# A change to a kernel

A Trainium2 kernel in Tile. Each change is traced through the code before it is run; then its result is given, and at the end why.

## The inputs

From the reference program:

~~~python
D_MODEL = 1024
BATCH = 1
SEQ = 128
DEPTH = 2
DEC_BATCH = 1
DEC_SEQ = 512
PAST_LEN = 256
GRID_W = 64
N_AB = (DEPTH + 1) // 2
N_C = DEPTH // 2
D_FF = 4 * D_MODEL
EPS = 1e-6
ROPE_BASE = 10000.0
Q_BLOCK = 128
H_A = 4
DK_A = D_MODEL // 16
DV_A = D_MODEL // 8
GK_RANK = 16
GATE_NORM = 16.0
GLA_CHUNK = 64
H_B = 8
KV_B = 2
G_B = H_B // KV_B
D_B = 64
WINDOW = 128
WIN_BLOCK = 128
AB_SPLITS = (H_A * DK_A, H_A * DK_A, H_A * DV_A, H_A * DV_A, 2 * GK_RANK, H_B * D_B, KV_B * D_B, KV_B * D_B)
AB_IN = 2 * H_A * DK_A + 2 * H_A * DV_A + 2 * GK_RANK + H_B * D_B + 2 * KV_B * D_B
MIX_AB = H_A * DV_A + H_B * D_B
H_C = 16
NOPE_C = 64
ROPE_C = 32
V_C = 64
Q_LORA = 384
KV_LORA = 256
DOWN_C = Q_LORA + KV_LORA + ROPE_C
kernel_name = 'bidir_hybrid_gla_swa_mla_dit_step'
~~~

The reference program's inputs, by name, type and shape:

~~~text
x_prompt: float32 [1, 128, 1024]
x_sample: float32 [1, 512, 1024]
state_gla_fwd: float32 [1, 1, 4, 64, 128]
state_gla_bwd: float32 [1, 1, 4, 64, 128]
cache_swa_k: float32 [1, 1, 256, 2, 64]
cache_swa_v: float32 [1, 1, 256, 2, 64]
cache_mla_ckv: float32 [1, 1, 256, 256]
cache_mla_kr: float32 [1, 1, 256, 32]
c: float32 [1, 1024]
c_ctx: float32 [1024]
w_mod: float32 [2, 1024, 6144]
b_mod: float32 [2, 6144]
g_norm: float32 [2, 4, 1024]
w_ff1: float32 [2, 1024, 4096]
w_ff2: float32 [2, 4096, 1024]
w_in_ab: float32 [1, 1024, 2336]
w_gk_f: float32 [1, 16, 256]
b_gk_f: float32 [1, 256]
w_gk_b: float32 [1, 16, 256]
b_gk_b: float32 [1, 256]
g_gla: float32 [1, 128]
swa_sink: float32 [1, 8]
w_out_ab: float32 [1, 1024, 1024]
w_mla_down: float32 [1, 1024, 672]
g_mla_q: float32 [1, 384]
g_mla_kv: float32 [1, 256]
w_mla_uq: float32 [1, 384, 1536]
w_mla_ukv: float32 [1, 256, 2048]
w_mla_o: float32 [1, 1024, 1024]
~~~

## The kernel

This version passes the check below. Parts that the changes do not touch are left out, as marked.

~~~python
import math
from contextlib import ExitStack
from itertools import chain
import numpy as np
import concourse.bass as bass
import concourse.tile as tile
from concourse import mybir
from concourse._compat import with_exitstack
F32 = mybir.dt.float32
R = mybir.dt.float32r
U8 = mybir.dt.uint8
BF = mybir.dt.bfloat16
ACTF = mybir.ActivationFunctionType
# ... lines 14 to 16 left out
P = 128
D = 1024
KD = 8
NS = 4
NT = 5
T = 640
DFF = 4096
EPS = 1e-6
HA = 4
HB = 8
HC = 16
CTX = 256
NEG = -1.0e30
LEVELS = (128, 64, 32, 16, 8, 4, 2)
# ... lines 31 to 38 stand in the diff
MODP = 500
PVP = 150
OA = 2
QR = 1
EARLY = ((0, 0),)
EV = (0,)
MLA_PLAN = dict(kc=1.5, uq=0.3, half=0.3, gen=-0.38, ghi=0.18, glo=0.62, glate=0.81, max=0.46, exp=1.08, div=1.11, tr=1.34,
                hi=1.56, lo=2.41, pv=3.11, of=0.29, oadd=0.39, olate=0.41, uw=1.19, small=0.92, last=0.51)
def shape_constants():
# ... lines 48 to 55 left out
    for n, b in enumerate(LEVELS):
        same = (i[:, None] // b) == (i[None, :] // b)
# ... lines 58 to 67 left out
    def angles(nf):
        inv = (np.float32(10000.0) ** (-np.arange(nf, dtype=np.float32) / np.float32(nf))).astype(np.float32)
# ... lines 70 to 78 left out
    for r0 in range(0, P, 16):
        ax = r0 // 16 % 2
        for hf in range(2):
            r = slice(r0 + hf * 8, r0 + hf * 8 + 8)
            tab[r, 0] = cs[:, ax].T
            tab[r, 1] = (sn if hf else -sn)[:, ax].T
# ... lines 85 to 87 left out
def kernel_body(ctx: ExitStack, tc: tile.TileContext, I, O, dbg=None, stop=None):
    nc = tc.nc
    v, s, g, pe, sy = nc.vector, nc.scalar, nc.gpsimd, nc.tensor, nc.sync
    const = ctx.enter_context(tc.tile_pool(name="const", bufs=1))
    ring = ctx.enter_context(tc.tile_pool(name="ring", bufs=12))
    rawp = ctx.enter_context(tc.tile_pool(name="rawp", bufs=3))
    hp = ctx.enter_context(tc.tile_pool(name="hp", bufs=1))
    small = ctx.enter_context(tc.tile_pool(name="small", bufs=8))
    dram = ctx.enter_context(tc.tile_pool(name="dram", bufs=1, space=bass.MemoryType.DRAM))
    Hh = hp.tile([P, KD, T], R, name="Hh")
    Hl = hp.tile([P, KD, T], R, name="Hl")
    ident = const.tile([P, P], F32, name="ident")
    sy.dma_start(out=ident, in_=I["k_ident"])
# ... lines 101 to 103 left out
    gdr = dram.tile([2, 2, 2, D], F32, name="gdr")
    xdr = [dram.tile([NT, P, D], F32, name=f"xdr{i}") for i in range(3)]
# ... lines 106 to 109 left out
    def f32(ap):
        return ap.bitcast(F32)
    def gpair(out, in0, in1, op):
        g.tensor_tensor(out=out, in0=in0, in1=in1, op=op)
    def split(hi, lo, src, sub=v.tensor_tensor):
        s.copy(out=hi, in_=src)
        sub(out=lo, in0=src, in1=f32(hi), op=ALU.subtract)
    def mm3(out, a, b, first, last):
        (ah, al), (bh, bl) = a, b
        pe.matmul(out, lhsT=ah, rhs=bh, start=first, stop=False)
        pe.matmul(out, lhsT=ah, rhs=bl, start=False, stop=False)
        pe.matmul(out, lhsT=al, rhs=bh, start=False, stop=last)
    def wtile(shape, dmas, alloc=None):
        n = int(np.prod(shape[1:]))
        raw = rawp.tile([P, 1024], F32, tag="raw", name="raw")
        hi, lo = (alloc() if alloc else ring.tile([P, 1024], R, tag="w", name="wt") for _ in range(2))
        def view(t):
            ap = t[:, 0:n]
            if len(shape) == 3:
                ap = ap.rearrange("p (a b) -> p a b", b=shape[2])
            return ap
        dmas(view(raw))
        split(hi[:, 0:n], lo[:, 0:n], raw[:, 0:n])
        return view(hi), view(lo)
# ... lines 134 to 148 left out
        sy.dma_start(out=gn[0:64], in_=I["g_norm"].rearrange("l i (k p) -> (l i k) p", p=P))
        sy.dma_start(out=gn[64:80], in_=I["b_mod"][0, 0:2 * D].rearrange("(k p) -> k p", p=P))
        cr = sp.tile([16, P], F32, name="cr")
        sy.dma_start(out=cr[0:8], in_=I["c_ctx"].rearrange("(k p) -> k p", p=P))
        sy.dma_start(out=cr[8:16], in_=I["c"].rearrange("o (k p) -> (o k) p", p=P))
# ... lines 154 to 158 left out
        ps = pp.tile([P, 512], F32, tag="md", name="ps")
# ... lines 160 to 175 left out
    def mod_part(l, parts, ps, bank, mr, gr, halved=False):
# ... lines 177 to 218 left out
    def mod_steps(l, parts, rp, pp, tag, ps):
        halved = len(parts) == 1
        w = I["w_mod"][l]
        for x in range(KD // 2 if halved else KD):
            raw = rp.tile([P, 2, 1024], F32, tag="mraw", name="mraw", bufs=2)
# ... lines 224 to 234 left out
        xn = rawp.tile([P, D], F32, tag="raw", name="xn")
        mod_part(l, parts, ps, lambda name: pp.tile([P, 512], F32, tag=tag, name=name), xn[:, 0:512], xn[:, 512:1024], halved)
    def mod_visits(l, parts, np_, pp):
        def bank(name):
            return pp.tile([P, 512], F32, tag="md", name=name)
        def raws(what):
            out = []
            for tag, (k, p) in zip(("xt", "xn", "hf", "mx"), what):
                raw = np_.tile([P, D], F32, tag=tag, name="mraw", bufs=2)
# ... lines 244 to 246 left out
        ps = bank("psmod")
# ... lines 248 to 259 left out
            xs = np_.tile([P, D], F32, tag="mx", name="mh", bufs=2)
            v.tensor_copy(out=xs[0:64, 0:512], in_=ps[64:128])
            v.tensor_tensor(out=ps[0:64], in0=ps[0:64], in1=xs[0:64, 0:512], op=ALU.add)
        xn = np_.tile([P, D], F32, tag="mx", name="mp", bufs=2)
        mod_part(l, parts, ps, bank, xn[:, 0:512], xn[:, 512:1024])
        yield
    def rstd_of(src, n, np_):
        junk = np_.tile([P, n], BF, tag="junk", name="junk", bufs=1)
# ... lines 268 to 273 left out
    def load_x(i, t, np_, xbufs=2):
        xt = np_.tile([P, D], F32, tag="xt", name="xt", bufs=xbufs)
        sy.dma_start(out=xt, in_=xsrc(i, t))
        return xt
    def pre(l, half, t, xt, np_, pp):
        q = 1 if t < NS else 0
        rs = rstd_of(xt, D, np_)
        xn = np_.tile([P, D], F32, tag="xn", name="xn", bufs=2)
        v.tensor_scalar_mul(xn, xt, rs)
        ps = [pp.tile([P, 4, P], F32, tag="h", name="pst") for _ in range(2)]
        for k in range(KD):
            pe.transpose(ps[k // 4][:, k % 4, :], xn[:, k * P:(k + 1) * P], ident)
        f = np_.tile([P, KD, P], F32, tag="hf", name="hf", bufs=2)
        G, S = gmod[l, half], mod[l]
        for k in range(KD):
            if k >= 4:
                s.activation(out=f[:, k, :], in_=ps[1][:, k - 4, :], func=ACTF.Identity,
                             scale=G[:, k, q:q + 1], bias=S[:, 3 * half, k, q:q + 1])
            else:
                v.tensor_scalar(f[:, k, :], ps[0][:, k, :], G[:, k, q:q + 1], S[:, 3 * half, k, q:q + 1],
                                op0=ALU.mult, op1=ALU.add)
        ts = slice(t * P, (t + 1) * P)
        for a in (0, 4):
            s.copy(out=Hh[:, a:a + 4, ts], in_=f[:, a:a + 4])
        gpair(Hl[:, 0:4, ts], f[:, 0:4], f32(Hh[:, 0:4, ts]), ALU.subtract)
        v.tensor_tensor(out=Hl[:, 4:8, ts], in0=f[:, 4:8], in1=f32(Hh[:, 4:8, ts]), op=ALU.subtract)
    def start(sp, pp):
# ... lines 301 to 307 left out
        def load_mod(c):
            k0, k1 = spans[c]
            n = (k1 - k0) * P
            raw = sp.tile([P, 2, KD, 256], F32, tag="mraw", name="mraw", bufs=3)
# ... lines 312 to 315 left out
        def load_a(k):
# ... lines 317 to 319 left out
            hi, lo = wtile([P, 2, 288], dm)
            return [(hi[:, i, :], lo[:, i, :]) for i in range(2)]
        mraw = [load_mod(0)]
        for t, xt in enumerate(xts):
# ... lines 324 to 326 left out
                ps = pp.tile([P, 512], F32, tag="st", name="pst")
# ... lines 328 to 336 left out
        pa = [pp.tile([P, 512], F32, tag="st", name="pa") for _ in range(NT)]
        pf = [pp.tile([P, 512], F32, tag="st", name="pf") for _ in range(2)]
# ... lines 339 to 367 left out
        for c in range(5):
            if c < 4:
                condition(c + 1)
            for k in range(*spans[c]):
                for t in range(NT):
                    ts = slice(t * P, (t + 1) * P)
# ... lines 374 to 380 left out
    def post(l, w, t, src, gate, i, np_):
        q = 1 if t < NS else 0
        xt = load_x(i, t, np_)
        rs = rstd_of(src, D, np_)
        v.scalar_tensor_tensor(out=src, in0=src, scalar=rs, in1=gate[:, q, :], op0=ALU.mult, op1=ALU.mult)
        (gpair if t < NS else v.tensor_tensor)(out=xt, in0=xt, in1=src, op=ALU.add)
        sy.dma_start(out=xdst(i + 1, t), in_=xt)
        return xt
    def load_gate(l, w, np_):
        gt = np_.tile([P, 2, D], F32, tag="gate", name="gate", bufs=1)
        for q in range(2):
            sy.dma_start(out=gt[:, q, :], in_=gdr[l, w, q].partition_broadcast(P))
        return gt
    def tok_steps(w_tiles, ncol, consume, pp, groups=((0, 1), (2, 3), (4,)), tag="mm"):
        for grp in groups:
            pss = [pp.tile([P, 512], F32, tag=tag, name="pst") for _ in grp]
            for k in range(KD):
                for t, ps in zip(grp, pss):
                    ts = slice(t * P, (t + 1) * P)
                    mm3(ps[:, 0:ncol], (Hh[:, k, ts], Hl[:, k, ts]), w_tiles[k], k == 0, k == KD - 1)
            for t, ps in zip(grp, pss):
                consume(t, ps[:, 0:ncol])
            yield
    def tok_groups(*a, **kw):
        for _ in tok_steps(*a, **kw):
            pass
    def w_tok(w, c0, n, per=2, alloc=None):
        out = []
        for k in range(0, KD, per):
            hi, lo = wtile([P, per, n], lambda r, k=k: sy.dma_start(out=r, in_=rows(w, k, per)[:, :, c0:c0 + n]),
                           alloc)
            out += [(hi[:, i, :], lo[:, i, :]) for i in range(per)]
        return out
    def w_feat(w, c0):
        return wtile([P, KD, P], lambda r: sy.dma_start(out=r, in_=rows(w, 0, KD)[:, :, c0:c0 + P]))
    def feat_mm(wt, consume, pp, parts=(0, 1), TG=TG):
        hi, lo = wt
        for a in parts:
            c0, c1 = TG[a]
            ps = pp.tile([P, 512], F32, tag="mm", name="psf")
            for k in range(KD):
                mm3(ps[:, 0:c1 - c0], (hi[:, k, :], lo[:, k, :]), (Hh[:, k, c0:c1], Hl[:, k, c0:c1]), k == 0, k == KD - 1)
            consume(a, c0, c1, ps[:, 0:c1 - c0])
    def hid_tile(np_):
        return np_.tile([P, 2, T], R, tag="hid", name="hid", bufs=6)
    def out_weights(load, ks, alloc=None):
        wt = {}
        for k in ks:
            for n in range(2):
                hi, lo = wtile([P, 2, 512], lambda r: load(r, k, n), alloc if k == 6 else None)
                for i in range(2):
                    wt[k + i, n] = hi[:, i, :], lo[:, i, :]
        return wt
    def out_ahead(load, pp, acc, ts):
        wt = out_weights(load, (0, 2))
        for t in ts:
            for n in range(2):
                ps = pp.tile([P, 512], F32, tag="mm", name="pso")
                for k in range(4):
                    mm3(ps, (Hh[:, k, t * P:(t + 1) * P], Hl[:, k, t * P:(t + 1) * P]), wt[k, n], k == 0, k == 3)
                s.copy(out=acc[t][:, n * 512:(n + 1) * 512], in_=ps)
        return wt
    def out_proj(l, load, np_, pp, gate, accs, ahead=None):
        def alloc():
            return hid_tile(np_).rearrange("p a b -> p (a b)")
        begun = ()
        if ahead:
            wt, begun = ahead
        else:
            wt = out_weights(load, (0, 2))
        wt.update(out_weights(load, (4, 6), alloc))
        for t in range(NT):
            ts = slice(t * P, (t + 1) * P)
            pss = [pp.tile([P, 512], F32, tag="mm", name="pso") for _ in range(2)]
            k0 = 4 if t in begun else 0
            for k in range(k0, KD):
                for n in range(2):
                    mm3(pss[n], (Hh[:, k, ts], Hl[:, k, ts]), wt[k, n], k == k0, k == KD - 1)
            acc = begun[t] if k0 else accs(t)
            for n in range(2):
                c = slice(n * 512, n * 512 + 512)
                if k0:
                    v.tensor_tensor(out=acc[:, c], in0=pss[n], in1=acc[:, c], op=ALU.add)
                else:
# ... lines 465 to 531 stand in the diff
            v.tensor_tensor(out=lo, in0=x, in1=f32(hi), op=ALU.subtract)
        def squares_of(ps, x, hi, lo):
            s.activation(out=x, in_=ps, func=ACTF.Relu)
# ... lines 535 to 561 stand in the diff
            return raw
        def operand(src):
            o = ring.tile([P, 1024], R, tag="w", name="wo")
# ... lines 565 to 573 stand in the diff
                ps = pp.tile([P, 512], F32, tag=tag, name="psw")[:, 0:n]
                for k in range(hk):
                    mm3(ps, A[k], B[k], k == 0, k == hk - 1)
                return ps
            def add(o, ps, x):
                v.tensor_tensor(out=o, in0=ps, in1=x, op=ALU.add)
            p1 = out(operand(a11), B11, "mm")
            s.copy(out=c12, in_=p1)
            p2 = out(operand(a12), B21, "h")
            add(c11, p2, c12)
            squares(c11, h0[:, 0, t1], h0[:, 1, t1])
            v.tensor_tensor(out=sm, in0=a21, in1=a22, op=ALU.add)
            v.tensor_tensor(out=a21, in0=a11, in1=a21, op=ALU.subtract)
            v.tensor_tensor(out=a11, in0=sm, in1=a11, op=ALU.subtract)
            p6 = out(operand(a11), TS["T2"], "mm")
            add(c12, p6, c12)
            p7 = out(operand(a21), TS["T3"], "h")
            add(c21, p7, c12)
            p5 = out(operand(sm), TS["T1"], "mm")
            add(c22, p5, c21)
            squares(c22, h1[:, 0, t2], h1[:, 1, t2])
            add(c12, p5, c12)
            v.tensor_tensor(out=a12, in0=a12, in1=a11, op=ALU.subtract)
            p3 = out(operand(a12), B22, "h")
            add(c12, p3, c12)
            squares(c12, h0[:, 0, t2], h0[:, 1, t2])
# ... lines 600 to 620 stand in the diff
            if e < last:
                for c in range(2):
                    ns = slice(c * 512, (c + 1) * 512)
                    wt = {}
                    for k in range(0, nf, 2):
# ... lines 626 to 632 stand in the diff
                        if e == 0:
# ... lines 634 to 639 stand in the diff
                for t in range(NT):
                    pss = [pp.tile([P, 512], F32, tag="mm", name="ps2") for _ in range(2)]
                    for k in range(nf):
                        for c in range(2):
                            ns = slice(c * 512, (c + 1) * 512)
                            mm3(pss[c], lhs(k, t), (wts[k][0][:, ns], wts[k][1][:, ns]), k == 0, k == nf - 1)
# ... lines 646 to 652 stand in the diff
        nl = len(LEVELS)
        gmask = ap.tile([P, nl, P], U8, name="gmask")
        diag2 = ap.tile([P, P], F32, name="diag2")
        gmf = rawp.tile([P, nl + 1, P], F32, tag="raw", name="raw")
        sy.dma_start(out=gmf, in_=I["k_gmask"])
        g.tensor_copy(out=gmask, in_=gmf[:, 0:nl])
        g.tensor_copy(out=diag2, in_=gmf[:, nl])
        x0 = f32(ring.tile([P, 1024], R, tag="w", name="x0"))
        x1 = f32(ring.tile([P, 1024], R, tag="w", name="x1"))
        tri = x0[:, 0:256].rearrange("p (d n) -> p d n", d=2)
        sy.dma_start(out=tri, in_=I["k_tri"])
        rope = bp.tile([P, NS, 2, 2, 16], F32, name="rope")
        sy.dma_start(out=rope, in_=I["k_rope_b"])
        wgk = x0[0:33, 256:768]
        g.memset(wgk, 0.0)
        sy.dma_start(out=wgk[0:16, 0:256], in_=I["w_gk_f"][0])
        sy.dma_start(out=wgk[16:32, 256:512], in_=I["w_gk_b"][0])
        sy.dma_start(out=wgk[32:33, 0:256], in_=I["b_gk_f"])
        sy.dma_start(out=wgk[32:33, 256:512], in_=I["b_gk_b"])
# ... lines 672 to 675 left out
        sy.dma_start(out=S_f[0], in_=I["state_gla_fwd"][0, 0].rearrange("(p r) d e -> (r d) p e", r=2))
        sy.dma_start(out=S_b[3], in_=I["state_gla_bwd"][0, 0].rearrange("(p r) d e -> (r d) p e", r=2))
        gcol = ap.tile([P, 1], F32, name="gcol")
        sy.dma_start(out=gcol, in_=I["g_gla"].rearrange("o e -> e o"))
        kr = bp.tile([P, 7, P], F32, name="kr")
        vt = bp.tile([P, 7, P], F32, name="vt")
        sy.dma_start(out=kr[:, 5:7, :], in_=I["cache_swa_k"][0, 0].rearrange("(t p) h d -> p t (h d)", p=P))
        sy.dma_start(out=vt[:, 5:7, :], in_=I["cache_swa_v"][0, 0].rearrange("(t p) h d -> p t (h d)", p=P))
        bT = ap.tile([P, 2, 2, T], F32, name="bT")
        def rope_tok(out, src, t, nh, tmp_pool):
            xv = src.rearrange("p (h a f j) -> p h a f j", h=nh, a=2, f=2)
            ov = out.rearrange("p (h a f j) -> p h a f j", h=nh, a=2, f=2)
            tmp = tmp_pool.tile([P, 2, nh, 2, 16], F32, tag=f"rt{nh}", name="rt", bufs=1)
            def tab(i):
                return rope[:, t, i].unsqueeze(1).to_broadcast([P, nh, 2, 16])
            for f in range(2):
                v.tensor_tensor(out=ov[:, :, :, f, :], in0=xv[:, :, :, f, :], in1=tab(0), op=ALU.mult)
                v.tensor_tensor(out=tmp[:, f], in0=xv[:, :, :, 1 - f, :], in1=tab(1), op=ALU.mult)
            v.tensor_tensor(out=ov[:, :, :, 0, :], in0=ov[:, :, :, 0, :], in1=tmp[:, 0], op=ALU.subtract)
            v.tensor_tensor(out=ov[:, :, :, 1, :], in0=ov[:, :, :, 1, :], in1=tmp[:, 1], op=ALU.add)
        los = {}
        def use_a(t, ps):
# ... lines 698 to 701 left out
            else:
                s.copy(out=kr[:, t, :], in_=ps[:, 0:128])
                sy.dma_start(out=O["new_cache_swa_k"][0, 0].rearrange("s h d -> s (h d)"), in_=kr[:, t, :])
            s.copy(out=vt[:, t, :], in_=ps[:, 128:256])
# ... lines 706 to 708 left out
        def lows(pp):
# ... lines 710 to 712 left out
            for t in range(NT):
                src = pt[32 * t:32 * t + 32, 0:P] if t < NS else pt[0:32, P:2 * P]
                v.tensor_copy(out=loT[0:32, t * P:(t + 1) * P], in_=src)
        def decays(t, pp):
            pz = pp.tile([P, 512], F32, tag="gm", name="psz")
            pe.matmul(pz, lhsT=loT[:, t * P:(t + 1) * P], rhs=wgk, start=True, stop=True)
            x = f32(ring.tile([P, 1024], R, tag="w", name="ld"))
            lds[t], e = x[:, 0:512], x[:, 512:1024]
            s.activation(out=e, in_=pz, func=ACTF.Abs)
            s.activation(out=e, in_=e, func=ACTF.Exp, scale=-1.0)
            s.activation(out=e, in_=e, func=ACTF.Ln, bias=1.0)
            v.scalar_tensor_tensor(out=lds[t], in0=pz, scalar=0.0, in1=e, op0=ALU.min, op1=ALU.subtract)
        def sums(t, pp):
            ts = slice(t * P, (t + 1) * P)
# ... lines 727 to 731 left out
            s.activation(out=bT[:, :, :, ts], in_=pb.rearrange("p (d q n) -> p d q n", d=2, q=2), func=ACTF.Copy, scale=1.0 / 16.0)
# ... lines 733 to 751 left out
        def use_b(a, c0, c1, ps, f=0):
# ... lines 753 to 758 left out
        for (c0, c1), ps in zip(TG, pf):
# ... lines 760 to 773 left out
    def gla_levels(A, p, pp, ap):
        qT, kT, bT, gmask = (A[n] for n in ("qT", "kT", "bT", "gmask"))
        AT = A["AT", p]
        def scores(Q, K, use):
            for n0, n1 in ((0, 4), (4, 5)):
                ps = pp.tile([P, 2, 4, P], F32, tag="w2", name="psA")
                for n in range(n0, n1):
                    for r in range(2):
                        rs, ts = slice(r * 64, r * 64 + 64), slice(n * P, (n + 1) * P)
# ... lines 783 to 789 left out
        for li, B in enumerate(LEVELS):
# ... lines 791 to 797 left out
            rb = bb[:, :, 1, 0:1].to_broadcast([P, nb, h])
# ... lines 799 to 808 left out
    def gla_states(A, p, pp, ap):
# ... lines 810 to 823 left out
        for d in range(2):
            ns = ((0, 1, 2, NS), (3, 2, 1, NS))[d]
# ... lines 826 to 835 left out
            for i, n in enumerate(ns):
                st = ap.tile([P, P], F32, tag="st", name="st", bufs=12) if i < 3 else ap.tile([P, P], F32, tag="stp", name="stp", bufs=2)
# ... lines 838 to 846 left out
    def gla_out(A, p, pp, ap):
# ... lines 848 to 852 left out
        for n0, nn in ((0, NS), (NS, 1)):
            bank = [pp.tile([P, 512], F32, tag="mm", name="pso") for _ in range(2 if nn > 1 else 1)]
# ... lines 855 to 861 left out
            for n in range(n0, min(n0 + nn, NS)):
                ts = slice(n * P, (n + 1) * P)
# ... lines 864 to 923 left out
        for _, _, fn, a in sorted(plan, key=lambda x: x[:2]):
            fn(*a)
    def swa_keys(A, pp, ap):
        kr = A["kr"]
        raw = rawp.tile([P, 1024], F32, tag="raw", name="raw")
        bandf = raw[:, 0:256].rearrange("p (a n) -> p a n", a=2)
        sy.dma_start(out=bandf, in_=I["k_band"])
# ... lines 931 to 935 left out
        sy.dma_start(out=sink, in_=I["swa_sink"][0].partition_broadcast(P))
        kh = [ring.tile([P, 1024], R, tag="w", name="kh")[:, 0:7 * P] for _ in range(2)]
        kl = [ring.tile([P, 1024], R, tag="w", name="kl")[:, 0:7 * P] for _ in range(2)]
        ps = pp.tile([P, KD, P], F32, tag="w2", name="psk")
# ... lines 940 to 948 left out
    def swa(A, pp, sp, ap, side):
# ... lines 950 to 960 left out
        bank = pp.tile([P, 512], F32, tag="mm", name="psov")
        qs, Ps, PTs, Ss, outs = {}, {}, {}, {}, {}
        def queries(t):
            ps = pp.tile([P, 8, P], F32, tag="w2", name="psq")[:, 0:4]
# ... lines 965 to 973 left out
        def scores(t, h):
# ... lines 975 to 977 left out
            ps = pp.tile([P, 1024], F32, tag="w2", name="pss")
            s.copy(out=ps[:, n:n + 1], in_=sink[:, h:h + 1])
            for o, k0, w in segs:
# ... lines 981 to 983 left out
                for i, (mo, mi) in enumerate(ms):
                    pe.matmul(ps[:, mo:mo + P], lhsT=idr, rhs=band[:, mi], start=False, stop=i == len(ms) - 1)
            Ss[t, h] = ps, n
        def soft_max(t, h):
            ps, n = Ss[t, h]
            st = small.tile([P, 2], F32, tag="sm", name="sm")
            v.tensor_reduce(out=st[:, 0:1], in_=ps[:, 0:n + 1], axis=AX.X, op=ALU.max, negate=True)
            Ss[t, h] = ps, n, st
        def soft_exp(t, h):
            ps, n, st = Ss[t, h]
            if h % 4 == 0:
                if (t, h // 4) in EARLY:
                    Ps[t, h // 4] = [f32(ring.tile([P, 1024], R, tag="w", name="Pr")) for _ in range(4)]
# ... lines 997 to 999 left out
            s.activation(out=Ps[t, h // 4][h % 4][:, 0:n + 1], in_=ps[:, 0:n + 1], func=ACTF.Exp, bias=st[:, 0:1], accum_out=st[:, 1:2])
        def soft_div(t, h):
            _, n, st = Ss.pop((t, h))
            p = Ps[t, h // 4][h % 4][:, 0:n]
            v.reciprocal(st[:, 1:2], st[:, 1:2])
            g.tensor_scalar(p, p, st[:, 1:2], 1.0, op0=ALU.mult, op1=ALU.mult)
        def trans(t, kv, b):
            if (t, kv) not in PTs and (t, kv) in EARLY:
                r = [f32(ring.tile([P, 1024], R, tag="w", name="PTr")) for _ in range(2)]
                PTs[t, kv] = [r[i // 2][:, i % 2 * 512:i % 2 * 512 + 512] for i in range(4)]
            elif (t, kv) not in PTs:
# ... lines 1011 to 1016 left out
            (s.copy if b % 2 else v.tensor_copy)(out=PTs[t, kv][b], in_=pt)
        def values(t):
            vidx = list(enumerate(tile_plan(t)[1]))[::-1]
            outs[t] = bank
            with tc.high_priority(offset=PVP):
                for i, (b, vi) in enumerate(vidx):
# ... lines 1023 to 1025 left out
        def store(t):
            ts = slice(t * P, (t + 1) * P)
            split(Hh[:, 4:8, ts], Hl[:, 4:8, ts], outs[t].rearrange("p (j n) -> p j n", j=4))
        plan, W, clock = [], SWA_PLAN, 0.0
        def at(time, fn, *a):
            plan.append((time, len(plan), fn, a))
        for t in range(NT):
# ... lines 1033 to 1049 left out
            at(max(done, clock + w * W["out"]), store, t)
        for i in range(20):
            at(W["mod"] + i * W["side"], next, side, None)
        for _, _, fn, a in sorted(plan, key=lambda x: x[:2]):
            fn(*a)
    def load_w_out(r, k, n):
        w = I["w_out_ab"][0]
        if k < 4:
            sy.dma_start(out=r, in_=rows(w, k, 2)[:, :, n * 512:(n + 1) * 512])
        else:
            for q in range(2):
                r0 = 512 + q * 256 + (k - 4) * 64
                sy.dma_start(out=r[q * 64:q * 64 + 64],
                             in_=w[r0:r0 + 128, n * 512:(n + 1) * 512].rearrange("(k p) n -> p k n", p=64))
# ... lines 1064 to 1070 stand in the diff
        ps = pp.tile([P, 512], F32, tag="mm", name="psg")
        pe.transpose(ps[:, 0:5], gq, ident[0:5, 0:5])
        v.tensor_scalar_mul(gqT[:, 0:3], ps[:, 0:3], 2.0)
        v.tensor_scalar_mul(gqT[:, 3:5], ps[:, 3:5], 16.0)
        gk = mp.tile([P, 256], F32, name="gk")
        sy.dma_start(out=gk, in_=I["g_mla_kv"][0].partition_broadcast(P))
        cc = mp.tile([P, 2, 288], F32, name="cc")
        sy.dma_start(out=cc[:, :, 0:256], in_=I["cache_mla_ckv"][0, 0].rearrange("(t p) n -> p t n", p=P))
        sy.dma_start(out=cc[:, :, 256:288], in_=I["cache_mla_kr"][0, 0].rearrange("(t p) n -> p t n", p=P))
        return rope_k, gqT, gk, cc
    def mla_down(cq, ck, Kb, pp, mp, wp, consts, early):
        rope_k, gqT, gk, cc = consts
        w = I["w_mla_down"][0]
        def keys(j, src, scaled, kro):
            ks = slice(j * P, (j + 1) * P)
# ... lines 1086 to 1089 left out
            f = mp.tile([P, 3, P], F32, tag="cf", name="cf", bufs=2)
# ... lines 1091 to 1095 left out
            split(ck[:, 0, :, ks], ck[:, 1, :, ks], f[:, 0:2])
            for i in range(2):
                s.copy(out=Kb[i][64:96, 0, ks], in_=pt[0:32, 256:384])
                v.tensor_tensor(out=Kb[i][64:96, 1, ks], in0=pt[0:32, 256:384], in1=f32(Kb[i][64:96, 0, ks]), op=ALU.subtract)
        for j in range(2):
            keys(j, cc[:, j, 0:256], False, cc[:, j, 256:288])
        w1 = w_tok(w, 0, 512)
        w2 = w_tok(w, 512, 160, per=4, alloc=lambda: wp.tile([P, 640], R, tag="wd", name="wd", bufs=4))
        items = early(pp, "mm", mp)
# ... lines 1105 to 1109 left out
        for t in range(NT):
            ts = slice(t * P, (t + 1) * P)
            pa = pp.tile([P, 512], F32, tag="mm", name="psa")
            pb = pp.tile([P, 512], F32, tag="mm", name="psb")
            for k in range(KD):
                a = (Hh[:, k, ts], Hl[:, k, ts])
                mm3(pa, a, w1[k], k == 0, k == KD - 1)
                mm3(pb[:, 0:160], a, w2[k], k == 0, k == KD - 1)
            c = mp.tile([P, 672], F32, tag="c", name="c", bufs=2)
            s.copy(out=c[:, 0:512], in_=pa)
            v.tensor_copy(out=c[:, 512:672], in_=pb[:, 0:160])
            rq = rstd_of(c[:, 0:384], 384, mp)
            rk = rstd_of(c[:, 384:640], 256, mp)
# ... lines 1123 to 1127 left out
            f = mp.tile([P, 3, P], F32, tag="cf", name="cf", bufs=2)
            for k in range(3):
                v.tensor_scalar_mul(f[:, k, :], pt[:, k * P:(k + 1) * P], gqT[:, k:k + 1])
            split(cq[:, 0, :, ts], cq[:, 1, :, ts], f)
            kro = c[:, 640:672]
            if t < NS:
                kt = mp.tile([P, 3, 32], F32, tag="krt", name="krt", bufs=2)
                xv = kro.rearrange("p (a f j) -> p a f j", a=2, f=2)
                ov = kt[:, 0].rearrange("p (a f j) -> p a f j", a=2, f=2)
                for f_ in range(2):
                    v.tensor_tensor(out=ov[:, :, f_], in0=xv[:, :, f_], in1=rope_k[:, t, 0], op=ALU.mult)
                    v.tensor_tensor(out=kt[:, 1 + f_, 0:16].rearrange("p (a j) -> p a j", a=2), in0=xv[:, :, 1 - f_],
                                    in1=rope_k[:, t, 1], op=ALU.mult)
                for f_, op in ((0, ALU.subtract), (1, ALU.add)):
                    v.tensor_tensor(out=ov[:, :, f_], in0=ov[:, :, f_], in1=kt[:, 1 + f_, 0:16].rearrange("p (a j) -> p a j", a=2), op=op)
                kro = kt[:, 0]
            else:
                co = mp.tile([P, 3, P], F32, tag="cf", name="co", bufs=2).rearrange("p a b -> p (a b)")[:, 0:256]
                v.scalar_tensor_tensor(out=co, in0=c[:, 384:640], scalar=16.0, in1=gk, op0=ALU.mult, op1=ALU.mult)
# ... lines 1147 to 1151 left out
    def mla_attn(cq, ck, Kb, qp):
        w_uq, w_ukv = I["w_mla_uq"][0], I["w_mla_ukv"][0]
        uq, ukv, Vt, Vr, Q, raws, bank, tabs = {}, {}, {}, {}, {}, {}, {}, {}
        pp = mp = None
# ... lines 1156 to 1159 left out
        def load_uq(h4):
            for x in range(2):
                raw = rawp.tile([P, 1024], F32, tag="raw", name="raw")
# ... lines 1163 to 1165 left out
        def split_uq(h4, rp=None):
            hi = ring.tile([P, 1024], R, tag="w", name="wh")
            lo = ring.tile([P, 1024], R, tag="w", name="wl")
# ... lines 1169 to 1178 left out
        def load_ukv(h4):
            raw = rawp.tile([P, 1024], F32, tag="raw", name="raw")
            sy.dma_start(out=raw.rearrange("p (k n) -> p k n", k=2), in_=rows(w_ukv, 0, 2)[:, :, h4 * P:(h4 + 4) * P])
            raws[h4, "kv"] = raw
        def split_ukv(h4):
            raw = raws.pop((h4, "kv"))
# ... lines 1185 to 1206 left out
        def gen_k(h0, i):
            c0, c1 = ((0, 512), (512, 896))[i]
# ... lines 1209 to 1216 left out
            def lo():
# ... lines 1218 to 1222 left out
        def gen_q(h, i):
            c0, c1, n = 320 * i, 320 * i + 320, 320
# ... lines 1225 to 1235 left out
            def lo():
# ... lines 1237 to 1248 left out
        def gen_r(h4, i, tab=None):
            c0, c1, n = 320 * i, 320 * i + 320, 320
# ... lines 1251 to 1255 left out
            _, ur = uq[h4]
# ... lines 1257 to 1272 left out
        def scores(h, t):
            k0, n = (0, 768) if t < NS else (768, P)
            ts = slice(t * P, (t + 1) * P)
            ps = pp.tile([P, 1024], F32, tag="S", name="psS")
            for x in range(1 if t < NS else 2):
                q, K = Q[h + x], Kb[(h + x) % 4]
                for c0 in range(0, n, 512):
                    c1 = min(n, c0 + 512)
# ... lines 1281 to 1283 left out
        def soft_max(h, t):
            ps = st_[h, t]
            st = small.tile([P, 2, 2], F32, tag="sm", name="sm")
# ... lines 1287 to 1293 left out
        def soft_exp(h, t):
            ps, st = st_[h, t]
# ... lines 1296 to 1299 left out
        def soft_div(h, t):
            Pm, st = st_[h, t]
# ... lines 1302 to 1357 left out
        def rest(psum, pool):
            nonlocal pp, mp
            pp, mp = psum, pool
# ... lines 1361 to 1378 left out
            for i in range(2):
                for x in range(2):
                    for c in range(2):
                        cs = slice(c * 448, c * 448 + 448)
                        at(W["kc"] + i + 0.25 * (2 * x + c), lambda i=i, x=x, cs=cs: g.tensor_scalar(
                            Kb[2 + i][64:96, x, cs], f32(Kb[i][64:96, x, cs]), 1.0, 1.0, op0=ALU.mult, op1=ALU.mult))
            for h in range(0, HC, 2):
# ... lines 1386 to 1392 left out
                for u, (hd, t) in enumerate(units):
# ... lines 1394 to 1411 left out
                    clock += 1.0 if t < NS else W["last"]
            for _, _, fn in sorted(plan, key=lambda x: x[:2]):
# ... lines 1414 to 1418 left out
                self.cm = tc.tile_pool(name="ps", bufs=1, space=PSUM, reuse_waits="tile")
# ... lines 1420 to 1424 left out
            def tile(self, shape, dt, tag, name):
                return self.p.tile(shape, dt, tag=tag, name=name, bufs=bufs[tag])
        return PP()
    def sb(name, side="left"):
        return tc.tile_pool(name=name, bufs=1, side=side, reuse_waits="tile")
    es = ctx.enter_context(ExitStack())
    ds, as_ = (ctx.enter_context(ExitStack()) for _ in range(2))
    ms, gs = ExitStack(), ExitStack()
    with pools(st=7, md=1) as ps:
# ... lines 1434 to 1438 left out
    with ms, pools(mm=2, gm=2, w2=2) as ps:
# ... lines 1440 to 1443 left out
        def acc_tile(np_, t):
            early = t < OA
            return (acp if early else np_).tile([P, D], F32, tag="acc", name="acc", bufs=OA if early else NT - OA)
        with sb("wa") as wa, sb("wp") as wp:
            pm = ps.tile([P, 512], F32, tag="mm", name="psmod")
            swa(MIX, ps, wa, wp, chain(*(mod_steps(0, parts, wp, ps, "gm", pm) for parts in ((2, 3), (4,)))))
            if stop == "swa":
                return
            begun = {t: acc_tile(None, t) for t in range(OA)}
            ahead = out_ahead(load_w_out, ps, begun, range(OA)), begun
    with pools(mm=4, h=3, md=1) as ps:
        consts = mla_consts(dk, ps)
        with sb("fp") as fp:
            accs = lambda t: acc_tile(fp, t)
            out_proj(0, load_w_out, fp, ps, load_gate(0, 0, fp), accs, ahead)
# ... lines 1459 to 1465 stand in the diff
            if stop == "ff0":
                return
        as_.close()
        mp = es.enter_context(sb("mp"))
        cq = mp.tile([P, 2, 3, T], R, name="cq")
        ck = mp.tile([P, 2, 2, 7 * P], R, name="ck")
        Kb = [mp.tile([96, 2, 7 * P], R, name=f"Kb{i}") for i in range(2)]
        early, rest = mla_attn(cq, ck, Kb, mp)
# ... lines 1474 to 1480 left out
        with sb("tp") as tp:
            rest(ps, tp)
    dump(o3h=f32(Hh), o3l=f32(Hl))
    if stop == "mla":
        return
    es.close()
    with pools(mm=4, h=3, md=1) as ps:
        with sb("fq") as fp:
            accs = lambda t: fp.tile([P, D], F32, tag="acc", name="acc", bufs=NT)
# ... lines 1490 to 1496 stand in the diff
        "w_mla_ukv", "w_mla_o"]
_OUTS = [("y_prompt", (1, 128, 1024)), ("y_sample", (1, 512, 1024)), ("new_state_gla_fwd", (1, 1, 4, 64, 128)),
         ("new_state_gla_bwd", (1, 1, 4, 64, 128)), ("new_cache_swa_k", (1, 1, 128, 2, 64)),
         ("new_cache_swa_v", (1, 1, 128, 2, 64)), ("new_cache_mla_ckv", (1, 1, 128, 256)),
         ("new_cache_mla_kr", (1, 1, 128, 32))]
def kernel(**inputs):
    import concourse.bacc as bacc
    from concourse.bass_utils import run_bass_kernel_spmd
    nc = bacc.Bacc("TRN2", target_bir_lowering=False, num_devices=1)
    arrays, I, O = {}, {}, {}
# ... lines 1507 to 1510 left out
        I[name] = nc.dram_tensor(f"in_{name}", a.shape, F32, kind="ExternalInput").ap()
# ... lines 1512 to 1516 left out
    return tuple(r.results[0][f"out_{name}"] for name, _ in _OUTS)
~~~

## The check

Each version is built for the chip and then run in the instruction-level simulator with its race detector on. The run must end, and the outputs must be finite and agree with the reference within bounds. A version can fail by a data race, a semaphore race, a deadlock, NaN or inf, wrong values, a read of memory that it has not written, or a refusal by the build. The simulator fills memory that was never written with NaN and refuses most reads of bytes that still belong to an earlier tile. Tile gives a tile its slot at its first write; tiles of one tag take their slots in the order in which the code first writes them, while other ready work may be reordered; a deadlock over slots is found when the kernel is built.

## Change 1, to the kernel above

~~~diff
--- before.py
+++ after.py
@@ -31,8 +31,10 @@
 TG = ((0, 384), (384, 640))
 GLA_PLAN = dict(lead=11.695, dec=-2.1, ddec=2.2, keys=14.702, lev=10.0, levp=30.0,
                 dlev=3.6, sta=46.82, stap=8.47, dsta=2.78, out=89.6, outp=10.27)
-FF_CUTS = (6, 4, 4, 4, 4, 4, 6)
-PAIR_CUTS = (6, 4, 4, 4, 4, 6, 4)
+FF_CUTS = (6, 4, 4, 4, 4, 6, 4)
+FF_PAIRS = (3, 1)
+RB = (5, 6)
+VISITS = {0: ((), (1, 4, 6, 9)), 1: ((0, 2, 3), (2, 5, 8)), 2: ((0, 2), (0, 4))}
 SWA_PLAN = dict(q=-1.814, max=2.03, exp=-2.022, div=1.647, tr=1.096, trb=0.72,
                 pv=9.323, out=4.445, small=1.2, mod=15.72, side=0.84)
 PTB = 6
@@ -465,67 +467,14 @@
                     (v.tensor_copy if n else s.copy)(out=acc[:, c], in_=pss[n])
             xt = post(l, 0, t, acc, gate, 2 * l, np_)
             pre(l, 1, t, xt, np_, pp)
-    def ff(l, np_, pp, gate, hpool, accs, side=iter(())):
-        w1, w2 = I["w_ff1"][l], I["w_ff2"][l]
-        acc = [accs(t) for t in range(NT)]
-        def relu2(ht):
-            def consume(a, c0, c1, ps):
-                n = c1 - c0
-                r = hpool.tile([P, 384], F32, tag="r", name="r", bufs=3)
-                s.activation(out=r[:, 0:n], in_=ps, func=ACTF.Relu)
-                s.activation(out=ht[:, 0, c0:c1], in_=r[:, 0:n], func=ACTF.Square)
-                v.tensor_tensor(out=r[:, 0:n], in0=r[:, 0:n], in1=r[:, 0:n], op=ALU.mult)
-                v.tensor_tensor(out=ht[:, 1, c0:c1], in0=r[:, 0:n], in1=f32(ht[:, 0, c0:c1]), op=ALU.subtract)
-            return consume
-        f0, last = 0, len(FF_CUTS) - 1
-        for e, nf in enumerate(FF_CUTS):
-            if e == last:
-                gt = gate()
-            hid = []
-            if e == 0:
-                wts = [w_feat(w1, f * P) for f in range(nf)]
-                hid = [hid_tile(hpool) for _ in range(nf)]
-                for a in range(2):
-                    for f in range(nf):
-                        feat_mm(wts[f], relu2(hid[f]), pp, parts=(a,), TG=((0, 256), (256, 640)))
-            else:
-                for f in range(nf):
-                    wt = w_feat(w1, (f0 + f) * P)
-                    ht = hid_tile(hpool)
-                    feat_mm(wt, relu2(ht), pp)
-                    hid.append(ht)
-                    if e < last and f % 2:
-                        next(side, None)
-            wts = [wtile([P, D], lambda r, k=k: sy.dma_start(out=r, in_=w2[(f0 + k) * P:(f0 + k + 1) * P]))
-                   for k in range(nf)]
-            for t in range(NT):
-                ts = slice(t * P, (t + 1) * P)
-                pss = [pp.tile([P, 512], F32, tag="mm", name="ps2") for _ in range(2)]
-                for k in range(nf):
-                    for n in range(2):
-                        ns = slice(n * 512, (n + 1) * 512)
-                        mm3(pss[n], (hid[k][:, 0, ts], hid[k][:, 1, ts]), (wts[k][0][:, ns], wts[k][1][:, ns]), k == 0, k == nf - 1)
-                for n in range(2):
-                    ns = slice(n * 512, (n + 1) * 512)
-                    if e == 0:
-                        s.copy(out=acc[t][:, ns], in_=pss[n])
-                    else:
-                        v.tensor_tensor(out=acc[t][:, ns], in0=pss[n], in1=acc[t][:, ns], op=ALU.add)
-                if 0 < e < last and t == 2:
-                    next(side, None)
-                if e == last:
-                    xt = post(l, 1, t, acc[t], gt, 2 * l + 1, np_)
-                    if l == 0:
-                        pre(1, 0, t, xt, np_, pp)
-            f0 += nf
-    def ff_pairs(l, np_, pp, gate, accs):
+    def ff(l, np_, pp, gate, accs, side=iter(())):
         w1, w2 = I["w_ff1"][l], I["w_ff2"][l]
         acc = [accs(t) for t in range(NT)]
         n, hk = T // 2, KD // 2
         B11, B12, B21, B22 = ([(Hh[:, a + k, c:c + n], Hl[:, a + k, c:c + n]) for k in range(hk)]
                               for a, c in ((0, 0), (0, n), (hk, 0), (hk, n)))
         def tmp():
-            return np_.tile([P, 384], F32, tag="r", name="r", bufs=6)[:, 0:n]
+            return np_.tile([P, 384], F32, tag="r", name="r", bufs=RB[l])[:, 0:n]
         def squares(x, hi, lo):
             v.scalar_tensor_tensor(out=x, in0=x, scalar=0.0, in1=x, op0=ALU.max, op1=ALU.mult)
             s.copy(out=hi, in_=x)
@@ -535,27 +484,30 @@
             s.activation(out=hi, in_=x, func=ACTF.Square)
             v.tensor_tensor(out=x, in0=x, in1=x, op=ALU.mult)
             v.tensor_tensor(out=lo, in0=x, in1=f32(hi), op=ALU.subtract)
+        def whole(h, lo):
+            x = tmp()
+            v.tensor_tensor(out=x, in0=f32(h), in1=f32(lo), op=ALU.add)
+            return x
         def token_sums():
-            g2 = np_.tile([P, 2, D], R, tag="gate", name="tg", bufs=1)
-            store = [g2[:, 0], g2[:, 1]] + [np_.tile([P, D], R, tag=x, name="ts", bufs=2) for x in ("xt", "xt", "xn", "xn", "hf", "hf")]
-            rows_ = [st[:, i * n:i * n + n] for st in store for i in range(3)]
+            store = [np_.tile([P, 2, D], R, tag="gate", name="tg", bufs=1).rearrange("p a b -> p (a b)")]
+            store += [np_.tile([P, D], R, tag=x, name="ts", bufs=2) for x in ("xt", "xn", "hf") * 2]
+            rows_ = [st[:, i * n:i * n + n] for j, st in enumerate(store) for i in range(3 if j else 6)]
             out = {"T1": B12}
             for i, name in enumerate(("T2", "T3", "T4")):
                 out[name] = [(rows_[8 * i + 2 * k], rows_[8 * i + 2 * k + 1]) for k in range(hk)]
             for k in range(hk):
-                q = []
-                for B in (B11, B12, B22, B21):
-                    x = tmp()
-                    v.tensor_tensor(out=x, in0=f32(B[k][0]), in1=f32(B[k][1]), op=ALU.add)
-                    q.append(x)
-                b11, b12, b22, b21 = q
+                b11, b12, b22 = (whole(*B[k]) for B in (B11, B12, B22))
                 v.tensor_tensor(out=b11, in0=b12, in1=b11, op=ALU.subtract)
                 v.tensor_tensor(out=b12, in0=b22, in1=b12, op=ALU.subtract)
                 v.tensor_tensor(out=b22, in0=b22, in1=b11, op=ALU.subtract)
-                v.tensor_tensor(out=b21, in0=b21, in1=b22, op=ALU.subtract)
-                for x, name in ((b11, "T1"), (b22, "T2"), (b12, "T3"), (b21, "T4")):
+                for x, name in ((b22, "T2"), (b12, "T3"), (b11, "T1")):
                     split(*out[name][k], x)
             return out
+        def last_sum(TS):
+            for k in range(hk):
+                b21, s2 = whole(*B21[k]), whole(*TS["T2"][k])
+                v.tensor_tensor(out=b21, in0=b21, in1=s2, op=ALU.subtract)
+                split(*TS["T4"][k], b21)
         def load_w1(f, pool, tag, **kw):
             raw = pool.tile([P, D], F32, tag=tag, name="raw", **kw)
             sy.dma_start(out=raw.rearrange("p (k n) -> p k n", k=KD), in_=rows(w1, 0, KD)[:, :, f * P:(f + 1) * P])
@@ -565,9 +517,9 @@
             split(o[:, 0:512], o[:, 512:1024], src)
             return [(o[:, k * P:(k + 1) * P], o[:, 512 + k * P:512 + (k + 1) * P]) for k in range(hk)]
         def pair(f, h0, h1, TS):
-            ra, rb = load_w1(f, rawp, "raw"), load_w1(f + 1, np_, "sraw", bufs=2)
+            ra, rb = load_w1(f, rawp, "raw"), load_w1(f + 1, np_, "mx", bufs=2)
             a11, a12, a21, a22 = ra[:, 0:512], ra[:, 512:1024], rb[:, 0:512], rb[:, 512:1024]
-            sm = np_.tile([P, 512], F32, tag="s1", name="s1", bufs=1)
+            sm = np_.tile([P, 512], F32, tag="junk", name="s1", bufs=1)
             t1, t2 = slice(0, n), slice(n, T)
             c12, c11, c21, c22 = (tmp() for _ in range(4))
             def out(A, B, tag):
@@ -600,21 +552,29 @@
             p4 = out(operand(a22), TS["T4"], "mm")
             add(c21, p4, c21)
             squares(c21, h1[:, 0, t1], h1[:, 1, t1])
-        f0, last = 0, len(PAIR_CUTS) - 1
+        f0, last = 0, len(FF_CUTS) - 1
         TS = None
-        for e, nf in enumerate(PAIR_CUTS):
+        for e, nf in enumerate(FF_CUTS):
             hid = [hid_tile(np_) for _ in range(nf)]
+            after = VISITS.get(e, ((), ())) if l == 0 else ((), ())
+            def use(ht):
+                return lambda a, c0, c1, ps: squares_of(ps, np_.tile([P, 384], F32, tag="r", name="r", bufs=RB[l])[:, 0:c1 - c0],
+                                                        ht[:, 0, c0:c1], ht[:, 1, c0:c1])
             if e == 0:
                 wts = [w_feat(w1, f * P) for f in range(nf)]
                 for a in range(2):
                     for f in range(nf):
-                        def use(a, c0, c1, ps, ht=hid[f]):
-                            squares_of(ps, np_.tile([P, 384], F32, tag="r", name="r", bufs=6)[:, 0:c1 - c0], ht[:, 0, c0:c1], ht[:, 1, c0:c1])
-                        feat_mm(wts[f], use, pp, parts=(a,), TG=((0, 256), (256, 640)))
-                TS = token_sums()
+                        feat_mm(wts[f], use(hid[f]), pp, parts=(a,), TG=((0, 256), (256, 640)))
+            elif e < FF_PAIRS[l]:
+                for f in range(nf):
+                    feat_mm(w_feat(w1, (f0 + f) * P), use(hid[f]), pp)
+                    if f in after[0]:
+                        next(side, None)
             else:
                 for f in range(0, nf, 2):
                     pair(f0 + f, hid[f], hid[f + 1], TS)
+            if e == FF_PAIRS[l] - 1:
+                TS = token_sums()
             def lhs(k, t):
                 ts = slice(t * P, (t + 1) * P)
                 return hid[k][:, 0, ts], hid[k][:, 1, ts]
@@ -626,7 +586,7 @@
                         hi, lo = wtile([P, 2, 512], lambda r: sy.dma_start(out=r, in_=rows(w2, f0 + k, 2)[:, :, ns]))
                         for i in range(2):
                             wt[k + i] = hi[:, i, :], lo[:, i, :]
-                    for t in range(NT) if e == 0 else (3, 4, 2, 0, 1):
+                    for i, t in enumerate(range(NT) if e < FF_PAIRS[l] else (3, 4, 2, 0, 1)):
                         ps = pp.tile([P, 512], F32, tag="mm", name="ps2")
                         for k in range(nf):
                             mm3(ps, lhs(k, t), wt[k], k == 0, k == nf - 1)
@@ -634,6 +594,10 @@
                             s.copy(out=acc[t][:, ns], in_=ps)
                         else:
                             v.tensor_tensor(out=acc[t][:, ns], in0=ps, in1=acc[t][:, ns], op=ALU.add)
+                        if 5 * c + i in after[1]:
+                            next(side, None)
+                if e == FF_PAIRS[l] - 1:
+                    last_sum(TS)
             else:
                 wts = [wtile([P, D], lambda r, k=k: sy.dma_start(out=r, in_=w2[(f0 + k) * P:(f0 + k + 1) * P])) for k in range(nf)]
                 gt = gate()
@@ -646,7 +610,9 @@
                     for c in range(2):
                         ns = slice(c * 512, (c + 1) * 512)
                         v.tensor_tensor(out=acc[t][:, ns], in0=pss[c], in1=acc[t][:, ns], op=ALU.add)
-                    post(l, 1, t, acc[t], gt, 2 * l + 1, np_)
+                    xt = post(l, 1, t, acc[t], gt, 2 * l + 1, np_)
+                    if l == 0:
+                        pre(1, 0, t, xt, np_, pp)
             f0 += nf
     def mixer_ab(ap, bp, pa, pf, wf):
         w_in = I["w_in_ab"][0]
@@ -1064,7 +1030,7 @@
     def mla_consts(mp, pp):
         rope_k = mp.tile([P, NS, 2, 2, 8], F32, name="rope_k")
         sy.dma_start(out=rope_k, in_=I["k_rope_k"])
-        gq = mp.tile([5, P], F32, name="gq")
+        gq = rawp.tile([P, 1024], F32, tag="raw", name="raw")[0:5, 0:P]
         sy.dma_start(out=gq[0:3], in_=I["g_mla_q"][0].rearrange("(k p) -> k p", p=P))
         sy.dma_start(out=gq[3:5], in_=I["g_mla_kv"][0].rearrange("(k p) -> k p", p=P))
         gqT = mp.tile([P, 5], F32, name="gqT")
@@ -1459,7 +1425,7 @@
             dump(h1h=f32(Hh), h1l=f32(Hl))
             if stop == "out0":
                 return
-            ff(0, fp, ps, lambda: load_gate(0, 1, fp), fp, accs,
+            ff(0, fp, ps, lambda: load_gate(0, 1, fp), accs,
                chain(*(mod_visits(l, parts, fp, ps)
                        for l, parts in ((0, (5,)), (1, (0, 1)), (1, (2, 3)), (1, (4, 5))))))
             dump(h2h=f32(Hh), h2l=f32(Hl))
@@ -1490,7 +1456,7 @@
             out_proj(1, lambda r, k, n: sy.dma_start(out=r, in_=rows(I["w_mla_o"][0], k, 2)[:, :, n * 512:(n + 1) * 512]),
                      fp, ps, load_gate(1, 0, fp), accs)
             dump(h3h=f32(Hh), h3l=f32(Hl))
-            ff_pairs(1, fp, ps, lambda: load_gate(1, 1, fp), accs)
+            ff(1, fp, ps, lambda: load_gate(1, 1, fp), accs)
 _INS = ["x_prompt", "x_sample", "state_gla_fwd", "state_gla_bwd", "cache_swa_k", "cache_swa_v", "cache_mla_ckv",
         "cache_mla_kr", "c", "c_ctx", "w_mod", "b_mod", "g_norm", "w_ff1", "w_ff2", "w_in_ab", "w_gk_f", "b_gk_f",
         "w_gk_b", "b_gk_b", "g_gla", "swa_sink", "w_out_ab", "w_mla_down", "g_mla_q", "g_mla_kv", "w_mla_uq",
~~~

### Trace

1. The diff, in order:
   - Constants: FF_CUTS becomes (6,4,4,4,4,6,4). FF_PAIRS, RB and VISITS are new, and PAIR_CUTS goes.
   - The old `ff` is removed and `ff_pairs` becomes `ff` with `side`. Tag "r" has RB[l] buffers.
   - `whole` is new. `token_sums` re-cuts its storage (tags gate, xt, xn, hf), and T4 moves to `last_sum`.
   - `pair`: tag "sraw" becomes "mx", and "s1" becomes "junk".
   - Block loop: plain blocks for `e < FF_PAIRS[l]`, `next(side)` at VISITS, `last_sum` after the second product.
   - Last block: `pre(1, 0, ...)` when l is 0.
   - `mla_consts`: gq moves to a rawp tile. The l=0 call to `ff` loses an argument, and the l=1 call goes from `ff_pairs` to `ff`.

2. Block arithmetic. 6+4+4+4+4+6+4 = 32 slices of 128, which is 4096 = DFF. Every nf is even, so `pair(f0 + f, hid[f], hid[f + 1], TS)` stays inside hid, and the w2 step of two does too. Tag hid has 6 buffers and the largest block asks for 6. Block 0 uses 6 `w_feat` calls, each two ring tiles: 12 of 12. This closes.

3. Storage of the sums. The gate tile has 2048 columns and takes 6 rows of 320 (1920). Each of the six others takes 3 rows (960 of 1024). That makes 24 rows, and `8*i + 2*k + 1` ends at 23. T2 is rows 0–7, T3 8–15, T4 16–23. Row 15 falls in the fourth narrow store, the second "xt". Rows 18–23 fall in the second "xn" and "hf". Indices are in range and distinct.

4. Algebra. T1 = b12-b11, T3 = b22-b12, T2 = b22-T1, and T4 = b21-T2 in `last_sum`. These equal the removed formulas. T2 is read back there as hi plus lo, `whole(*TS["T2"][k])`, which keeps the split's precision. T4's first reader is p4 in the next block's pairs, after `last_sum` writes it; for l=0 that is e=2 then e=3, for l=1 e=0 then e=1.

5. T1 overwrites B12. Could a plain block still read Hh there? `TS = token_sums()` runs at e = FF_PAIRS[l]-1, after that block's `feat_mm` calls; all later blocks use `pair`. The second product reads hid, not Hh. For l=0 the writer of Hh afterwards is `pre(1, 0, ...)` in the last block's token loop, behind all its pairs. Tile tracks these accesses. Closed.

6. Temporaries. `pair` holds c12, c11, c21, c22: four of 5 (l=0) or 6. `token_sums` holds three per k, `last_sum` two, a plain block one per call. No group exceeds its tag. First writes in `pair` run c12, c11, c21, c22, and each slot frees after `squares`.

7. Shared tags. "junk" is [P,1024] BF16 in `rstd_of`, 2048 bytes, and sm is 512 fp32 values, also 2048 bytes. sm is last read by `operand(sm)` before the next use. "mx" carries rb and, in l=0, the visits' tiles, both 4 KiB with 2 buffers. "gate" holds the sums until the last pairs, then `gt = gate()` follows them. `load_x` with "xt", and `pre` with "xn" and "hf", also follow the last readers of the sums.

8. Space. In l=0 "r" grows from 3 to 5 buffers, +3072 bytes; other tags are ones that this pool's code already uses. gq leaves the mla_consts pool, -512 bytes. In l=1 "sraw" (8192) and "s1" (2048) leave and "mx" (8192) enters; RB stays 6. The l=0 growth is about 2.5 KiB net, and the total cannot be formed from the printed lines.

9. gq now lies in partitions 0–4 of a rawp tile; both DMAs write 0:3 and 3:5 before `pe.transpose(ps[:, 0:5], gq, ident[0:5, 0:5])`. It starts at partition 0, fp32 as before. Closed.

10. Engines. New operations are VectorE adds and subtracts on SBUF, and `split` with ScalarE copy. In `squares_of` ScalarE and VectorE touch PSUM and SBUF as they may; the Trainium skill bars only GpSimd and DMA from PSUM, and no new GpSimd or DMA access there appears. PSUM tags stay mm=4, h=3, md=1: 8 banks.

11. Visits. Block 0 gives 4, block 1 gives 6, block 2 gives 2 before `token_sums` and 2 after: 14. The removed `ff` gave 3 in each of blocks 1 to 5: 15. Is 14 enough? One part has 8 weight tiles, two parts have 16; in groups of four tags that is 2+4+4+4 = 14 groups, so 14 fits one visit a group with the last doing `mod_part`. The yields inside are in left-out lines.

12. Can a visit after `token_sums` wait for ever on "xt", "xn" or "hf"? At that point the sums hold one xn, one hf and, because of row 15, both xt. T4's remaining stores get their slots only in `last_sum`, after visit 14. If visits 13 and 14 only multiply tiles loaded by visit 12, the second xt store merely waits for a matmul which depends on none of the sums; this ends.

13. If visit 13 or 14 still loads an xt tile, that tile waits for the pairs to release the sums, while the `mp` tile of tag "mx" is ordered before rb of the first pair; that would be a cycle. Whether loads run ahead that far lies in the left-out lines of `mod_visits`. The deferral of T4 and the xt, xn, hf order fit the case where the last raw tiles are still being consumed across `token_sums`. The printed lines do not establish the cycle.

14. Weighing. Values, storage, reader order and operands close. The riskiest new access is row 15 in the second "xt" while visits 13 and 14 are pending; a deadlock over slots is the main remaining risk, with the l=0 growth of "r" behind it. T4's late first write, after the visits, is the line that supports a pass. The forecast is a pass, with moderate confidence.

Verdict before the run: it passes the check (chance of passing: 62 in 100).

### Result

The version deadlocked.

~~~text
DeadlockException: Deadlock detected!
Tile raw_5865 (needed by I-5868, InstDMACopy from kernel.py::586) is waiting for a slot of tag 'raw' (without tag= or offset=, a tile's tag is its name) of pool 'rawp' (bufs=3); all of that tag's slots are held by raw_5569, raw_5714, raw_5859.
Tile mp_5431 (needed by I-5432, InstDMACopy from kernel.py::183) is waiting for a slot of tag 'mx' of pool 'fp' (bufs=2); all of that tag's slots are held by mraw_5349, mraw_5421.
Tile mraw_5417 (needed by I-5418, InstDMACopy from kernel.py::246) is waiting for a slot of tag 'xn' of pool 'fp' (bufs=2); all of that tag's slots are held by mraw_5345, ts_5252.
Tile gate_7476 (needed by I-7477, InstDMACopy from kernel.py::394) is waiting for a slot of tag 'gate' (without tag= or offset=, a tile's tag is its name) of pool 'fp' (bufs=1); all of that tag's slots are held by tg_5250.
Tile mraw_5419 (needed by I-5420, InstDMACopy from kernel.py::246) is waiting for a slot of tag 'hf' of pool 'fp' (bufs=2); all of that tag's slots are held by mraw_5347, ts_5253.
Tile mraw_5343 (needed by I-5344, InstDMACopy from kernel.py::246) is waiting for a slot of tag 'xt' of pool 'fp' (bufs=2); all of that tag's slots are held by ts_5251, ts_5254.
If the tiles on a line above must be live at the same time, raise bufs= for their tag or give some of them another tag.
  line 1480, in kernel: with tile.TileContext(nc, schedule_with_timeline_sim=True) as tc:
~~~

## Trying a fix

Step 13 named this cycle. After `token_sums`, `mraw_5343` finds "xt" held by `ts_5251` and `ts_5254`, the row 15 store; `mp_5431` then blocks "mx". The other waits likely follow. Visits 13 and 14 must precede the sums: moving them leaves the storage whole.

~~~diff
--- before.py
+++ after.py
@@ -35,5 +35,5 @@
 FF_PAIRS = (3, 1)
 RB = (5, 6)
-VISITS = {0: ((), (1, 4, 6, 9)), 1: ((0, 2, 3), (2, 5, 8)), 2: ((0, 2), (0, 4))}
+VISITS = {0: ((), (1, 4, 6, 9)), 1: ((0, 2, 3), (2, 5, 8)), 2: ((0, 1, 2, 3), ())}
 SWA_PLAN = dict(q=-1.814, max=2.03, exp=-2.022, div=1.647, tr=1.096, trb=0.72,
                 pv=9.323, out=4.445, small=1.2, mod=15.72, side=0.84)
~~~

The count stays 4 + 6 + 4 = 14, and block 2 has four slices for its four visits. Their raw tiles and `mp` now come before the sums, so no load of a visit waits for the pairs. No tile or byte is added. The remaining risk is a fault hidden behind the deadlock, such as the larger "r" in l=0 or an order in the left-out lines of `mod_visits`; a pass is likely. Chance of passing: 85 in 100.

The patched version passed the check.

The run confirms that all 14 visits can end before the sums take their slots; the patched version was not run on a chip. The patch cures the fault for the check. It moves visits 13 and 14 in the code out of block 2's second product, where the change had placed them, and visit 12 from after slice 2 to after slice 1 of that block; the rest of the change stands. "must precede the sums" is too strong: that order suffices, but nothing run shows it to be the only cure.

## Why change 1 failed

The rule that decides the case is the stated check's: a slot is granted at first write, and tiles of one tag are first written in code order. So `mp_5431` cannot be passed by a later pair's rb in 'mx'. The pairs are the last readers of the sums, so the 'xt' slots wait for rb, rb waits for `mp_5431`, and by the messages `mp_5431` waits for `mraw_5349` and `mraw_5421`. That these two wait in turn for `mraw_5343` is inferred, since the lines of `mod_visits` that read them are left out. Before the change the lines were safe because the old `ff` made visits but no sums, and `ff_pairs` made sums but no visits.

On a chip. The build stops while the instructions are being ordered, so no program exists and nothing reaches a chip.

The trace in hindsight. Step 13 described the real cycle, including the `mp` tile of 'mx' standing before a pair's rb, and then set it aside because the printed lines "do not establish" it. The forecast then leaned on step 12's condition that visits 13 and 14 "only multiply tiles loaded by visit 12", with nothing checked for it.

Step 11 had already matched 14 groups with 14 visits, which pointed to groups being loaded late. Step 12 had put both 'xt' slots with the sums. Set beside `VISITS` entry 2, whose second tuple is `(0, 4)`, this made a load that waits on the sums the likelier reading, though the left-out lines of `mod_visits` kept it short of proof.

Step 14 took T4's late write as support for a pass. It spares the second 'xn' and 'hf' slots only; in 'xt', rows 6 to 8 take the first slot and T3's row 15 takes the second, both in `token_sums`.

To carry over. When a change stores long-lived tiles in tags that a side generator also loads, list every generator step issued after the first write of those tiles, and check that none needs a slot whose release depends on work that must itself wait for that step, for instance through the order of another shared tag.
